# A change to a kernel

A Trainium2 kernel in Tile. Each change is traced through the code before it is run; then its result is given, and at the end why.

## The inputs

From the reference program:

~~~python
D_MODEL = 1024
BATCH = 1
SEQ = 512
DEPTH = 1
CTX_LEN = 256
GRID_W = 64
S5_WIDTH = D_MODEL // 4
S5_CH_PER_GROUP = 16
S5_GROUPS = S5_WIDTH // S5_CH_PER_GROUP
S5_STATE = 64
CONV_HEAD_DIM = 64
CONV_WIDTH = D_MODEL - S5_WIDTH
CONV_HEADS = CONV_WIDTH // CONV_HEAD_DIM
CONV_ROW_WIDTH = CONV_WIDTH // 2
CONV_TAPS = 3
D_MIX = S5_WIDTH + CONV_WIDTH
D_IN_PROJ = S5_WIDTH + 3 * CONV_WIDTH
N_EXPERT_GROUPS = 4
EXPERTS_PER_GROUP = 4
N_EXPERTS = N_EXPERT_GROUPS * EXPERTS_PER_GROUP
TOP_K_IN_GROUP = 2
D_EXPERT = D_MODEL // 2
N_MOD = 6
RMS_EPS = 1e-6
DT_MIN = 1e-3
DT_MAX = 1e-1
kernel_name = 'hybrid_s5_shortconv_hmoe_prefix_dit'
~~~

The reference program's inputs, by name, type and shape:

~~~text
x: float32 [1, 512, 1024]
c: float32 [1, 1024]
ctx: float32 [1, 256, 1024]
c_ctx: float32 [1024]
w_mod: float32 [1, 1024, 6144]
b_mod: float32 [1, 6144]
norm1_g: float32 [1, 1024]
norm2_g: float32 [1, 1024]
w_in: float32 [1, 1024, 2560]
s5_lambda_re: float32 [1, 2, 16, 64]
s5_lambda_im: float32 [1, 2, 16, 64]
s5_log_dt: float32 [1, 2, 16]
s5_b_re: float32 [1, 2, 16, 64, 16]
s5_b_im: float32 [1, 2, 16, 64, 16]
s5_c_re: float32 [1, 2, 16, 16, 64]
s5_c_im: float32 [1, 2, 16, 16, 64]
s5_d: float32 [1, 256]
w_glu: float32 [1, 256, 256]
b_glu: float32 [1, 256]
conv_w: float32 [1, 3, 768]
w_out: float32 [1, 1024, 1024]
router_group_w: float32 [1, 1024, 4]
router_group_b: float32 [1, 4]
router_expert_w: float32 [1, 1024, 16]
router_expert_b: float32 [1, 16]
expert_w1: float32 [1, 16, 1024, 512]
expert_w3: float32 [1, 16, 1024, 512]
expert_w2: float32 [1, 16, 512, 1024]
final_g: float32 [1024]
~~~

## The kernel

This version passes the check below. Parts that the changes do not touch are left out, as marked.

~~~python
from contextlib import ExitStack
import concourse.bass as bass
import concourse.tile as tile
from concourse import mybir
from concourse._compat import with_exitstack
F32 = mybir.dt.float32
F32R = mybir.dt.float32r
BF = mybir.dt.bfloat16
I32 = mybir.dt.int32
AF = mybir.ActivationFunctionType
OP = mybir.AluOpType
KB = 256
CAP = 96
# ... lines 14 to 19 left out
):
    nc = tc.nc
    V, S, P, T, D = nc.vector, nc.scalar, nc.gpsimd, nc.tensor, nc.sync
    X_AXIS = mybir.AxisListType.X
    def dump(name, ap):
        if dbg is not None and name in dbg:
            D.dma_start(dbg[name], ap)
# ... lines 27 to 35 left out
    psp = ctx_.enter_context(tc.tile_pool(name="psp", bufs=1, space=bass.MemoryType.PSUM))
    drp = ctx_.enter_context(tc.tile_pool(name="drp", bufs=1, space=bass.MemoryType.DRAM))
    made = {}
    def at(kb, shape, part=128, dt=F32):
        n = 1
        for q in shape:
            n *= q
        off = int(round(kb * 1024))
        assert off + 4 * n <= AR_KB * 1024, (kb, shape)
        key = (off, n, dt)
        if key not in made:
            made[key] = nc.alloc_sbuf_tensor_at(f"b{off}_{n}_{len(made)}", [128, n], dt, offset=base + off).ap()
        a = made[key][0:part]
        if len(shape) == 1:
            return a
        names = "abcdef"[:len(shape)]
        kw = {names[i]: shape[i] for i in range(1, len(shape))}
        return a.rearrange(f"p ({' '.join(names)}) -> p {' '.join(names)}", **kw)
    def atr(kb, shape, part=128):
        return at(kb, shape, part, F32R)
# ... lines 56 to 60 left out
    bank = [psp.tile([128, 512], F32, name=f"bank{i}") for i in range(8)]
    groups = {"a": [0, 1, 2, 3], "v": [4, 7], "s": [5, 6], "c": [0, 1, 2], "m": [4, 7], "w": list(range(8)),
              "e": list(range(7)), "t": [7]}
    bctr = {g: 0 for g in groups}
    def nb(g="w"):
        b = bank[groups[g][bctr[g] % len(groups[g])]]
        bctr[g] += 1
        return b
    def ct(shape, dt, name):
        return cst.tile(shape, dt, name=name)
    def mm(o, l, r, start, stop):
        T.matmul(o, l, r, start=start, stop=stop)
# ... lines 73 to 86 left out
    vec = at(R_ODD, [128], part=16)
    vec2 = at(R_ODD + 0.5, [128], part=44)
    XC = [at(R_X + 4 * i, [1024]) for i in range(4)] + [at(R_HC + 4 * i, [1024]) for i in range(2)]
    wm_slot = [at(R_RING + 4 * i, [2, 512]) for i in range(8)]
    R2 = at(R_ODD + 1, [128], part=32)
    LD = ct([128, 2, 8], F32, "LD")
    Bt = at(R_SM, [2, 2, 8, 16])
    Braw, Crr = (at(q, [2, 2048], part=16) for q in (R_MINT, R_W))
    def x_rows(o, i):
        for j in range(2):
            D.dma_start(o[j * 64:(j + 1) * 64], dap(x, (2 * i + j) * 1024, [[8192, 64], [1, 1024]]))
    def load_mod(q):
        D.dma_start(wm_slot[q % 8], dap(w_mod, q % 8 * 128 * 6144 + q // 8 * 512, [[6144, 128], [1024, 2], [1, 512]]))
    def load_x(i):
        x_rows(XC[i], i)
    def load_c(i):
        for j in range(4):
            D.dma_start(XC[4 + i][j * 32:(j + 1) * 32], dap(ctx, (4 * i + j) * 1024, [[8192, 32], [1, 1024]]))
# ... lines 105 to 110 left out
    P.iota(jp, pattern=[[1, 128]], base=0, channel_multiplier=-1)
# ... lines 112 to 134 left out
    def w_load(t, off):
        D.dma_start(t, dap(w_in, off, [[2560, 128], [2560 * 128, 8], [1, 128]]))
# ... lines 137 to 150 left out
    ident = ct([128, 128], F32, "ident")
    V.tensor_scalar(ident, jp, 0.0, None, op0=OP.is_equal)
    tri = ct([128, 128], BF, "tri")
    V.tensor_scalar(tri, jp, 0.0, None, op0=OP.is_gt)
    ones_b = ct([128, 128], BF, "ones_b")
# ... lines 156 to 161 left out
    def tr(o, i, n=None):
        n = i.partition_size() if n is None else n
        T.transpose(o, i, ident[0:n, 0:n])
# ... lines 165 to 170 left out
        V.tensor_scalar(o.bitcast(I32), v[0].bitcast(I32), 1, None, op0=OP.logical_shift_right)
# ... lines 172 to 180 left out
    b = nb("s")
# ... lines 182 to 191 left out
    V.tensor_add(sel, ident[:, 0:2], ident[:, 32:34])
    V.tensor_add(sel, sel, ident[:, 64:66])
    V.tensor_add(sel, sel, ident[:, 96:98])
    selb = ct([98, 1], F32, "selb")
    V.tensor_add(selb, sel[0:98, 0:1], ident[0:98, 97:98])
# ... lines 197 to 202 left out
    def mod_pair(half, kp):
        if kp == 0:
            mb[:] = [nb("v"), nb("v")]
        for s in range(2):
            for k in (2 * kp, 2 * kp + 1):
                mm(mb[s][group(k)], scp[:, k], wm_slot[k][:, s], k < 4, k >= 4)
# ... lines 209 to 214 left out
    def mod_columns(half):
        b = nb("v")
        for s in range(2):
            for m4 in range(4):
                mm(b[:, (s * 4 + m4) * 2:(s * 4 + m4) * 2 + 2], mrow[:, half, s, m4 * 128:(m4 + 1) * 128], sel, True, True)
        hs = slice(half * 4, half * 4 + 4)
        for s in range(2):
            V.tensor_add(modT[:, s * 8 + half * 4:s * 8 + half * 4 + 4],
                         b[:, s * 8:s * 8 + 8].rearrange("p (m s) -> p m s", s=2),
                         vT[:, 16 + s * 8 + half * 4:20 + s * 8 + half * 4, None].to_broadcast([128, 4, 2]))
        V.scalar_tensor_tensor(Asc[:, hs], modT[:, 8 + half * 4:12 + half * 4], 1.0,
                               vT[:, 32 + half * 4:36 + half * 4, None].to_broadcast([128, 4, 2]),
# ... lines 227 to 232 left out
        V.tensor_scalar(n, xc, 1.4426950408889634, MAGIC, op0=OP.mult, op1=OP.add)
# ... lines 234 to 237 left out
        V.tensor_scalar(q, r, cs[6], None, op0=OP.mult)
        for k in range(5, -1, -1):
            V.scalar_tensor_tensor(q, q, cs[k], r, op0=OP.add, op1=OP.mult)
        V.tensor_scalar(n, n, 127.0, 0.0, op0=OP.add, op1=OP.max)
        V.tensor_scalar(xc.bitcast(I32), n, 8388608.0, None, op0=OP.mult)
        V.scalar_tensor_tensor(o, q, 1.0, xc, op0=OP.add, op1=OP.mult)
    def vsincos(so, co, th, t):
        k, r, r2, ps_, pc_, q = t
        V.tensor_scalar(k, th, 0.6366197723675814, MAGIC, op0=OP.mult, op1=OP.add)
# ... lines 247 to 252 left out
        V.scalar_tensor_tensor(ps_, ps_, 0.0, r2, op0=OP.add, op1=OP.mult)
        V.scalar_tensor_tensor(ps_, ps_, -1.6666654611e-1, r2, op0=OP.add, op1=OP.mult)
        V.scalar_tensor_tensor(ps_, ps_, 1.0, r, op0=OP.add, op1=OP.mult)
        yield
        V.tensor_scalar(pc_, r2, 2.443315711809948e-5, -1.388731625493765e-3, op0=OP.mult, op1=OP.add)
        V.scalar_tensor_tensor(pc_, pc_, 0.0, r2, op0=OP.add, op1=OP.mult)
        V.scalar_tensor_tensor(pc_, pc_, 4.166664568298827e-2, r2, op0=OP.add, op1=OP.mult)
        V.scalar_tensor_tensor(pc_, pc_, -0.5, r2, op0=OP.add, op1=OP.mult)
        V.tensor_scalar(pc_, pc_, 1.0, None, op0=OP.add)
        V.tensor_scalar(q, k, 0.25, -0.375, op0=OP.mult, op1=OP.add)
        V.tensor_scalar(q, q, MAGIC, None, op0=OP.add)
        V.tensor_scalar(q, q, -MAGIC, None, op0=OP.add)
        V.scalar_tensor_tensor(q, q, -4.0, k, op0=OP.mult, op1=OP.add)
        V.tensor_scalar(r, q, 1.0, None, op0=OP.is_equal)
        V.scalar_tensor_tensor(r2, q, 3.0, r, op0=OP.is_equal, op1=OP.add)
# ... lines 268 to 271 left out
        V.tensor_scalar(k, q, 2.0, None, op0=OP.is_ge)
        V.tensor_scalar(k, k, -2.0, 1.0, op0=OP.mult, op1=OP.add)
        V.tensor_mul(so, so, k)
        V.scalar_tensor_tensor(k, q, 2.0, r, op0=OP.is_equal, op1=OP.add)
# ... lines 276 to 299 left out
    def s5_turn_lam():
        b = nb("s")
        tr(b[:, 0:32], R2)
        V.tensor_copy(lam, b[:, 0:32].rearrange("p (r d) -> p r d", r=2))
    def s5_turn(dst):
        b = nb("s")
        for ri in range(2):
            for h in range(16):
                i_ = Crr[:, ri, h * 128:h * 128 + 128] if dst else Braw[:, ri, h::16]
                T.transpose(b[:, (ri * 16 + h) * 16:(ri * 16 + h) * 16 + 16], i_, ident[0:16, 0:16])
# ... lines 310 to 312 left out
    def s5_small():
        vexp(dt, LD.rearrange("p a b -> p (a b)"), t16[0:4])
        V.tensor_mul(al, lam, dt[:, None, :].to_broadcast([128, 2, 16]))
# ... lines 316 to 324 left out
        for lo, n, m in ((2, 1, 1), (3, 2, 2), (5, 4, 4)):
            sh = [128, 16, n]
            cmul(V, apw[:, 0, :, lo:lo + n], apw[:, 1, :, lo:lo + n],
                 apw[:, 0, :, 1:1 + n], apw[:, 1, :, 1:1 + n],
                 apw[:, 0, :, m:m + 1].to_broadcast(sh), apw[:, 1, :, m:m + 1].to_broadcast(sh),
# ... lines 330 to 363 left out
        qb = [qf[:, i, :, None].to_broadcast([128, 16, 16]) for i in range(2)]
# ... lines 365 to 377 left out
    def s5_input(d):
# ... lines 379 to 383 left out
        pw = [apw[:, ri, gs, sl][:, :, :, None].to_broadcast(sh) for ri in range(2)]
        bv = [bb[:, ri, gs, :][:, :, None, :].to_broadcast(sh) for ri in range(2)]
        yield from cmul_steps(MinT[d][:, 0], MinT[d][:, 1], pw[0], pw[1], bv[0], bv[1], mt1, mt2, 2.4)
    def s5_input_turned(d):
        for ri in range(2):
            for g4 in range(2):
                b = nb("s")
# ... lines 391 to 393 left out
    def s5_phasors():
# ... lines 395 to 397 left out
        while n < 96:
            m = min(n - 1, 96 - n)
            sh = [128, 16, m]
            cmul(V, W[:, 0, :, n:n + m], W[:, 1, :, n:n + m], W[:, 0, :, 1:m + 1], W[:, 1, :, 1:m + 1],
                 W[:, 0, :, n - 1:n].to_broadcast(sh), W[:, 1, :, n - 1:n].to_broadcast(sh),
# ... lines 403 to 405 left out
    def s5_output(d):
        ct1 = at(R_TMP, [4, 9, 16])
        ct2 = at(R_TMP + 2.25, [4, 9, 16])
        for q in range(2):
# ... lines 410 to 413 left out
            pw = [apw[:, ri, gs, sl][:, :, :, None].to_broadcast(sh) for ri in range(2)]
            cv_ = [CT[:, d, ri, gl][:, :, None, :].to_broadcast(sh) for ri in range(2)]
            yield from cmul_steps(CA[:, d, 0, gl], CA[:, d, 1, gl], pw[0], pw[1], cv_[0], cv_[1], ct1, ct2, 1.4)
    bbd = [at(R_SM + 2 * d, [2, 8, 32]) for d in range(2)]
    Kt = at(R_MINT, [8, 15, 16], part=32)
    kd = ct([32, 16], F32, "kd")
    kb = at(R_ODD + 2.5, [8, 16], part=32)
    jk = ct([32, 16], I32, "jk")
    m0 = ct([32, 16], F32, "m0")
    def s5_inside(d):
        if d == 0:
            P.iota(jk, pattern=[[1, 16]], base=16, channel_multiplier=-1)
            V.tensor_scalar(kd, jk, 0.0, None, op0=OP.is_equal)
            V.tensor_scalar(m0, jk, 16.0, None, op0=OP.is_equal)
            V.tensor_add(kd, kd, m0)
            V.tensor_mul(kb, kd[:, None, :].to_broadcast([32, 8, 16]), dcol[:, :, None].to_broadcast([32, 8, 16]))
# ... lines 430 to 436 left out
    def s5_inside_mm(d):
        for g4 in range(2):
            b = nb("s")
            for g in range(4):
                gp = g4 * 4 + g
                for ri in range(2):
                    mm(b[0:32, g * 128:(g + 1) * 128], bbd[d][:, ri, gp],
# ... lines 444 to 481 left out
    def turned_rows(i):
        for g in range(2):
            b = nb("a")
# ... lines 485 to 507 left out
    b = nb("s")
# ... lines 509 to 542 left out
    def row_load(n, to=None, e=D):
        if n < 24 or to is not None:
            q, k2 = n // 4, n % 4
            e.dma_start(mslot[n % 3] if to is None else to,
                        dap(w_mod, 2 * k2 * 128 * 6144 + 2048 + q * 512, [[6144, 128], [6144 * 128, 2], [1, 512]]))
# ... lines 548 to 551 left out
    ul, uc = [bank[5], bank[6]], bank[4]
# ... lines 553 to 555 left out
    for n in range(3):
        row_load(n)
# ... lines 558 to 567 left out
    for k2 in range(4):
        b = nb("a")
        for k in range(2):
            for i in range(2):
                tr(b[:, k * 256 + i * 128:k * 256 + (i + 1) * 128], XC[4 + i][:, (2 * k2 + k) * 128:(2 * k2 + k + 1) * 128])
        for k in range(2):
            q = 2 * k2 + k
# ... lines 575 to 596 left out
    def block_mm(i):
        b = zb[i] = nb("c")
# ... lines 599 to 627 left out
    def s5_drive(h):
        if h == 0:
            S.activation(U[:, :, 0:64], U[:, :, 96:160], AF.Copy)
        for gp in range(4 * h, 4 * h + 4):
            b = nb("s")
            for d in range(2):
                for ri in range(2):
                    for g in range(2):
# ... lines 636 to 638 left out
                        mm(b[g * 64:(g + 1) * 64, o:o + 96], Min[:, d, ri, gp, g * 64:(g + 1) * 64], rhs, True, True)
# ... lines 640 to 644 left out
    def s5_scan(d):
# ... lines 646 to 656 left out
        S.activation(T2, r8[:, d * 8:d * 8 + 8, None].to_broadcast([128, 8, 96]), AF.Copy)
# ... lines 658 to 660 left out
        V.tensor_tensor_scan(f2(vR), f2(T2), f2(T1), 0.0, op0=OP.mult, op1=OP.add)
        yield 2.1
        V.tensor_tensor_scan(f2(vI), f2(T2), f2(T3), 0.0, op0=OP.mult, op1=OP.add)
# ... lines 664 to 685 left out
    def s5_rows(g4):
        b = nb("s")
        for g in range(4):
            gp = g4 * 4 + g
            o = b[:, g * 128:(g + 1) * 128]
            for d in range(2):
                for ri in range(2):
                    mm(o, Sbd[:, d, ri, gp], CA[:, d, ri, gp, 1 - d:9 - d].rearrange("p a b -> p (a b)"),
                       d == 0 and ri == 0, False)
            for gg in range(2):
                mm(b[gg * 64:(gg + 1) * 64, g * 128:(g + 1) * 128], U[:, gg * 8 + gp, 96:160],
# ... lines 697 to 708 left out
    def s5_gelu_turned():
        for j4 in range(2):
            b = nb("s")
# ... lines 712 to 714 left out
    def s5_glu():
        for mo in range(2):
            b = nb("s")
            for ki in range(2):
                mm(b, wg[:, ki, mo * 128:(mo + 1) * 128], gT[:, ki].rearrange("p j c -> p (j c)"), ki == 0, ki == 1)
# ... lines 720 to 726 left out
    def row_unit(u, slots=None):
        q, k4 = u // 2, u % 2
        if k4 == 0:
            rowb[0] = nb("m")
        for k2 in range(2):
            sl = mslot[(2 * u + k2) % 3] if slots is None else slots[k2]
            for k in (4 * k4 + 2 * k2, 4 * k4 + 2 * k2 + 1):
                mm(rowb[0][group(k)], sc[:, k:k + 1].to_broadcast([128, 32]), sl[:, k % 2], k < 4, k >= 4)
            if slots is None:
                row_load(2 * u + k2 + 3)
    def row_sum(q):
        S.activation(acc[q][0:97], rowb[0][0:97], AF.Copy)
    def row_wide(q):
        b = nb("m")
        mm(b, selb.to_broadcast([98, 128]), acc[q][0:98], True, True)
        if q // 2 == 2:
            V.scalar_tensor_tensor(acc[q], b, 1.0, g2, op0=OP.add, op1=OP.mult)
            if q == 4:
                D.dma_start(g2, dap(norm2_g, 512, [[0, 128], [1, 512]]))
        else:
            S.activation(acc[q], b, AF.Copy)
    def mod_rows():
        for u in range(12):
            if u % 2 == 0 and u:
                row_wide(u // 2 - 1)
            row_unit(u)
            if u % 2:
                row_sum(u // 2)
            yield
        row_wide(5)
        yield
    td = drp.tile([640, 1024], F32, name="td")
    yd = drp.tile([640, 1024], F32, name="yd")
    tab = drp.tile([6 * CAP * 16, 4], I32, name="tab")
    colF = ct([128, 4], F32, "colF")
    P.iota(colF, pattern=[[128, 4]], base=0, channel_multiplier=1, allow_small_or_imprecise_dtypes=True)
    eI = ct([128, 16], F32, "eI")
    P.iota(eI, pattern=[[1, 16]], base=0, channel_multiplier=0, allow_small_or_imprecise_dtypes=True)
    dec = ct([128, 4], F32, "dec")
    P.iota(dec, pattern=[[-1, 4]], base=4, channel_multiplier=0, allow_small_or_imprecise_dtypes=True)
    slotI = ct([128, CAP], F32, "slotI")
    P.iota(slotI, pattern=[[1, CAP]], base=0, channel_multiplier=0, allow_small_or_imprecise_dtypes=True)
    dumpF = ct([128, 1], F32, "dumpF")
# ... lines 770 to 776 stand in the diff
    V.tensor_copy(Dt[:, :, :, 2], tileF)
    wr = ct([128, 8, 20], F32, "wr")
    wr_g = at(197, [2, 16])
    wr_e = at(197.25, [2, 64])
    P.dma_start(wr_g, dap(router_group_w, 0, [[16, 128], [2048, 2], [1, 16]]))
    P.dma_start(wr_e, dap(router_expert_w, 0, [[64, 128], [8192, 2], [1, 64]]))
    V.tensor_copy(wr[:, :, 0:4], wr_g.rearrange("p h (j n) -> p (h j) n", j=4))
    V.tensor_copy(wr[:, :, 4:20], wr_e.rearrange("p h (j n) -> p (h j) n", j=4))
    def chunk(q):
        return slice(q // 4 * 512 + q % 4, q // 4 * 512 + 512, 4)
# ... lines 787 to 794 stand in the diff
             [:, k2 % 2 * 2:k2 % 2 * 2 + 2], [2, 512]) for src in (expert_w1, expert_w3) for k2 in range(4)] for e in range(16)] + [[]]
    w2 = [[(expert_w2[0, e, k * 128:(k + 1) * 128], [1024]) for k in range(4)] for e in range(16)]
    AHEAD, LEAD, REST = 6, 3, 2
    pieces += w13[0] + w2[0] + w13[1][0:LEAD]
    for e in range(1, 16):
        pieces += w13[e][LEAD:8] + w13[e + 1][0:LEAD]
        if e < 14:
            pieces += w2[e]
        elif e == 14:
            pieces += w2[14][0:4 - REST]
        else:
            pieces += w2[14][4 - REST:4] + w2[15]
    n_load = [0]
    n_split = [0]
    def load_to(n):
        while n_load[0] <= min(n, len(pieces) - 1):
            src, sh = pieces[n_load[0]]
            d = D.dma_start(at(ring[n_load[0] % len(ring)], sh), src)
            loads.append(d)
            if n_load[0] >= 22:
                after(d, loads[n_load[0] - 6], "few loads in flight")
            n_load[0] += 1
    loads = []
    def split_to(n):
        while n_split[0] <= min(n, len(pieces) - 1):
            m = n_split[0]
            sh = pieces[m][1]
            r = ring[m % len(ring)]
            split(at(r, sh), atr(hps[m % len(hps)], sh), atr(r, sh))
            n_split[0] += 1
    XR = [at(80 + 4 * i, [1024]) for i in range(4)]
# ... lines 826 to 835 left out
    psb = [[bank[4 + i] for i in range(4)], [bank[i] for i in range(4)]]
    lgb = bank[6]
    def wo_load(n):
        if n < 16:
            h, k = todo[n]
            D.dma_start(wor[n % NWO], w_out[0, k * 128:(k + 1) * 128, h * 512:(h + 1) * 512])
# ... lines 842 to 861 left out
    def columns_of_rows():
        rowp = (accp[2], accp[1])
        b = bank[3]
        for j in range(2):
            for k in range(8):
                tr(b[:, j * 8 + k:j * 8 + k + 1], rowp[j][0:1, chunk(k)])
        V.tensor_copy(AST.rearrange("p a b -> p (a b)"), b[:, 0:16])
        V.tensor_mul(wrA, wr, AST[:, 0, :, None].to_broadcast([128, 8, 20]))
        for k in range(8):
            mm(b[:, 32:52], AST[:, 1, k:k + 1].to_broadcast([128, 128]), wr[:, k], k == 0, k == 7)
# ... lines 872 to 901 left out
    for q in range(4):
        D.dma_start(accp[q][97:98, :], dap(b_mod, 2048 + q * 1024, [[1024, 1], [1, 1024]]))
    for i in range(1, 18):
# ... lines 905 to 907 left out
        if i == 3:
            D.dma_start(g2, dap(norm2_g, 0, [[0, 128], [1, 512]]))
# ... lines 910 to 925 left out
    groups["s"] = [0, 1, 2]
# ... lines 927 to 930 left out
    for i in range(4):
        x_rows(XR[i], i)
    zt = at(187, [1024])
    zb = zt.bitcast(BF)
    P.memset(zt, 0.0)
    P.dma_start(yd[512:640, :], zt)
    P.dma_start(td[512:640, :], zt)
    for n in range(8):
# ... lines 939 to 945 left out
        if n:
            load_to(n - 1)
    assert not tasks
    Mb = ct([128, 4, 16], BF, "Mb")
    OF = ct([128, 4, 2, 4, 4], F32, "OF")
    RM = ct([128, 4, 16], F32, "RM")
    G12 = ct([128, 4, 2], F32, "G12")
    ss2 = ct([128, 2, 4], F32, "ss2")
    rs = ct([128, 4], F32, "rs")
    rst = ct([128, 16], F32, "rst")
    tTs = [at(187 + 2 * i, [4, 128]) for i in range(4)]
    junk2 = at(144, [256]).bitcast(BF)
    def add_x(i, h):
        r = slice(h * 512, h * 512 + 512)
        if h == 0:
            t = at(102 + 2 * (i % 2), [512])
            V.tensor_mul(t, psb[h][i], mx2[h])
            V.tensor_add(XR[i][:, r], t, XR[i][:, r])
        else:
            V.tensor_add(XR[i][:, r], psb[h][i], XR[i][:, r])
    def x_squares(i, h):
        S.activation(junk2, XR[i][:, h * 512:h * 512 + 512], AF.Square, accum_out=ss2[:, h, i:i + 1])
    def x_turned(i, h):
        r = slice(h * 512, h * 512 + 512)
        b = bank[(4, 5, 7)[i % 3] if h == 0 or i < 3 else 0]
        for k in range(4):
            tr(b[:, k * 128:(k + 1) * 128], XR[i][:, chunk(h * 4 + k)])
        if h == 0:
            x_squares(i, h)
        D.dma_start(yd[i * 128:(i + 1) * 128, r], XR[i][:, r])
        if h == 0 or i % 2:
            S.activation(flat(tTs[i]), b, AF.Copy)
        else:
            V.tensor_copy(flat(tTs[i]), b)
    def logits(i, h):
# ... lines 981 to 994 stand in the diff
    wo_parts(11)
    T.matmul(lgb, zb[:, 0:128], zb[:, 0:512], start=True, stop=False, skip_group_check=True)
    x_turned(0, 0)
    wo_mm(9)
    add_x(3, 0)
    for n in range(10, 16):
        if n < 13:
            x_turned(n - 9, 0)
        wo_parts(n + 2)
        wo_mm(n)
        if n < 14:
            logits(n - 10, 0)
# ... lines 1007 to 1013 stand in the diff
    for i in range(4):
# ... lines 1015 to 1038 stand in the diff
    def top(val, oh, mx, w):
        sh = list(val.shape)
        bc = lambda q: q[:, :, :, None].to_broadcast(sh)
        V.reduce_max(mx, val, axis=X_AXIS)
        V.tensor_tensor(oh, val, bc(mx), op=OP.is_equal)
        V.tensor_mul(oh, oh, dec[:, None, None, :].to_broadcast(sh))
        V.reduce_max(w, oh, axis=X_AXIS)
        V.tensor_tensor(oh, oh, bc(w), op=OP.is_equal)
    gs1, gp_, dm = (ct([128, 4], F32, q) for q in ("gs1", "gp_", "dm"))
    pe, w4, m2 = (ct([128, 4, 4], F32, q) for q in ("pe", "w4", "m2"))
    m1, w5 = (ct([128, 4, 5], F32, q) for q in ("m1", "w5"))
    oh1 = at(196.5, [4, 5, 4])
    oh2, e2 = (at(197 + q / 4, [4, 4, 4]) for q in range(2))
    l5 = lg.rearrange("p i (g e) -> p i g e", g=5)
    top(l5, oh1, m1, w5)
    ohg, oh1, gl, eg = oh1[:, :, 0], oh1[:, :, 1:5], l5[:, :, 0], l5[:, :, 1:5]
    gm, m1 = m1[:, :, 0:1], m1[:, :, 1:5]
    V.scalar_tensor_tensor(e2, oh1, -1e30, eg, op0=OP.mult, op1=OP.add)
    top(e2, oh2, m2, w4)
    for k, oh in enumerate((oh1, oh2)):
        V.tensor_mul(OF[:, :, k], oh, ohg[:, :, :, None].to_broadcast([128, 4, 4, 4]))
    of = OF.rearrange("p i k g e -> p i k (g e)")
    V.tensor_add(Mb, of[:, :, 0], of[:, :, 1])
    b = bank[7]
    mm(b[:, 0:64], tri, Mb.rearrange("p i e -> p (i e)"), True, False)
    for q in range(3):
        for i in range(q + 1, 4):
# ... lines 1066 to 1076 stand in the diff
    sil, hh, hT_h, hT_l = 32, 34, 144, 145.5
    def gather(e):
# ... lines 1079 to 1085 stand in the diff
        P.indirect_dma_start(out=yd[:, :], out_offset=bass.IndirectOffsetOnAxis(ap=ix, axis=0),
                             in_=src, in_offset=None, bounds_check=639, oob_is_err=True, compute_op=OP.add)
    st = {}
    def columns(e, h):
        if e > 15:
            return
        xg = at(XG, [1024], part=CAP)
        b = st["x", e, h] = nb()
        for k in range(4):
            q = h * 4 + k
            tr(b[:, k * CAP:(k + 1) * CAP], xg[:, chunk(q)])
    def parts(e, h):
        if e > 15:
            return
        z = st["x", e, h][:, 0:4 * CAP].rearrange("p (a b) -> p a b", a=4)
        split(z, atr(XHs[e % 2], [8, CAP])[:, h * 4:h * 4 + 4], atr(XLs[e % 2], [8, CAP])[:, h * 4:h * 4 + 4])
    def first_parts(h):
        z = at(XLs[0], [8, CAP])[:, h * 4:h * 4 + 4]
        for k in range(3, -1, -1):
            q = 4 * h + k
            S.activation(z[:, k], X0[h][:, k * CAP:(k + 1) * CAP], AF.Identity, scale=AST[:, 0, q:q + 1],
                         bias=AST[:, 1, q:q + 1])
        split(z, atr(XHs[0], [8, CAP])[:, h * 4:h * 4 + 4], atr(XLs[0], [8, CAP])[:, h * 4:h * 4 + 4])
    n_used = [0]
    cntI = ct([128, 17], I32, "cntI")
    def gates(part):
        if part == 0:
            V.tensor_sub(pe, gl, gm.to_broadcast([128, 4, 4]))
            S.activation(pe, pe, AF.Exp)
            V.reduce_sum(gs1, pe, axis=X_AXIS)
            V.reciprocal(gp_, gs1)
            V.tensor_sub(w4, m2, m1)
            V.tensor_mul(w4, w4, ohg)
            V.reduce_sum(dm, w4, axis=X_AXIS)
            S.activation(dm, dm, AF.Exp)
            return
        g1, g2_ = G12[:, :, 0], G12[:, :, 1]
        V.tensor_scalar(g1, dm, 1.0, None, op0=OP.add)
        V.reciprocal(g1, g1)
        V.tensor_mul(g1, g1, gp_)
        V.tensor_mul(g2_, g1, dm)
        G = ct([128, 4, 2], F32, "G")
        V.tensor_copy(G, G12)
        for q in range(3):
            V.tensor_copy(Dg[:, :, :, q], G)
            if q < 2:
                V.tensor_sub(G, G, Dg[:, :, :, q])
    def slots(D_, n, o, b_):
        b = at(o, [8 * 16 * n // 2]).bitcast(BF).rearrange("p (j e f) -> p j e f", j=8, e=16)
        V.tensor_tensor(b, OF.rearrange("p i k g e -> p (i k) (g e)")[:, :, :, None].to_broadcast([128, 8, 16, n]),
                        D_.rearrange("p i k f -> p (i k) f")[:, :, None, :].to_broadcast([128, 8, 16, n]), op=OP.mult)
        s_ = b_[0:CAP, 0:16 * n]
        for j in range(8):
# ... lines 1139 to 1145 stand in the diff
        V.tensor_copy(cntF[:, 0:16], b[:, 0:16])
        V.reduce_max(cntF[:, 16:17], cntF[:, 0:16], axis=X_AXIS)
        V.tensor_copy(cntI, cntF)
    def used():
        n_used[0] += 1
        load_to(n_used[0] + len(ring) - 1)
        split_to(n_used[0] + AHEAD - 1)
    def piece(q=0):
        n = n_used[0] + q
        sh = pieces[n][1]
        return atr(hps[n % len(hps)], sh), atr(ring[n % len(ring)], sh)
    def up_(e, w, k2):
        if e > 15:
            return
        if k2 == 0:
            st["h", e, w] = nb()
        b = st["h", e, w]
        XH, XL = atr(XHs[e % 2], [8, CAP]), atr(XLs[e % 2], [8, CAP])
        wh, wl = piece()
        for kk in range(2):
            k = 2 * k2 + kk
            mm3(b[0:CAP], XH[:, k], XL[:, k], wh[:, kk], wl[:, kk], k == 0, k == 7)
    def gated(e):
        S.activation(at(sil, [512], part=CAP), st["h", e, 0][0:CAP], AF.Silu)
    def hidden(e):
        s_, h_ = at(sil, [512], part=CAP), at(hh, [512], part=CAP)
        V.tensor_mul(h_, s_, st["h", e, 1][0:CAP])
    def ht(e):
        p = (hT_h, hT_l) if e < 15 else (XHs[0], XHs[0] + 1.5)
        return [atr(q, [4, CAP]) for q in p]
    def hidden_t(e):
        h_ = at(hh, [512], part=CAP)
        b = nb()
        for k in range(4):
            tr(b[:, k * CAP:(k + 1) * CAP], h_[:, k * 128:(k + 1) * 128])
        split(b[:, 0:4 * CAP].rearrange("p (a b) -> p a b", a=4), *ht(e))
    def down(e, k, hs=(0, 1)):
        if k == 0 and hs[0] == 0:
            st["y", e] = [nb(), nb()]
        yb = st["y", e]
        hH, hL = ht(e)
        wh, wl = piece(k if len(hs) == 1 else 0)
        for h in hs:
            r = slice(h * 512, h * 512 + 512)
            mm3(yb[h][0:CAP], hH[:, k], hL[:, k], wh[:, r], wl[:, r], k == 0, k == 3)
    def rows(e, hs=(0, 1)):
        if e < 0:
            return
        yb = st["y", e]
        yt = at(YO if e < 15 else XG, [1024], part=CAP)
        for h in hs:
            r = slice(h * 512, h * 512 + 512)
# ... lines 1198 to 1203 stand in the diff
    V.reduce_sum(rk, em, axis=X_AXIS)
# ... lines 1205 to 1244 stand in the diff
    yH, yl = ([atr(fr[q], [1024], part=CAP) for q in p] for p in ((12, 5), (13, 6)))
    oT = [atr(q, [4, 128], part=CAP) for q in (fr[14], 195)]
    yf = [at(fr[8 + q], [1024]) for q in range(4)]
    ss3 = ct([128, 2, 4], F32, "ss3")
    rs3 = ct([128, 4], F32, "rs3")
    t3 = ct([128, 2, 4], F32, "t3")
    eps4 = ct([128, 1], F32, "eps4")
    P.memset(eps4, 4e-6)
    half = [slice(h * 512, h * 512 + 512) for h in range(2)]
    def final_loads():
        for i in range(4):
            D.dma_start(yL_[i], yd[i * 128:(i + 1) * 128, :])
    def final_parts(e, h):
        yt, r = at(YO if e < 15 else XG, [1024], part=CAP), half[h]
        S.activation(yH[e - 14][:, r], yt[:, r], AF.Copy)
        V.tensor_sub(yl[e - 14][:, r], yt[:, r], f32(yH[e - 14][:, r]))
    def places(e):
        for i in range(4):
            V.tensor_scalar(OH0[i], slotI, RM[:, i, e:e + 1], None, op0=OP.is_equal)
    def places_turned(e):
        b = nb()
        for i in range(4):
            tr(b[0:CAP, i * 128:(i + 1) * 128], OH0[i])
        S.activation(oT[e - 14].rearrange("p a b -> p (a b)"), b[0:CAP], AF.Copy)
    def placed(h):
        for i in range(4):
            b = st["f", i, h] = nb()
            for e in range(2):
                mm(b, oT[e][:, i], yH[e][:, half[h]], e == 0, False)
                mm(b, oT[e][:, i], yl[e][:, half[h]], False, e == 1 and (i, h) not in by_pe)
    by_pe = ((3, 0), (3, 1))
    def added(i, h):
        if (i, h) in by_pe:
            mm(st["f", i, h], ident, yL_[i][:, half[h]], False, True)
        else:
            V.tensor_add(yL_[i][:, half[h]], yL_[i][:, half[h]], st["f", i, h])
    def total(i, h):
        return st["f", i, h] if (i, h) in by_pe else yL_[i][:, half[h]]
    def squared(i, h):
        S.activation(at(fr[7], [512]), total(i, h), AF.Square, accum_out=ss3[:, h, i:i + 1])
    def rooted(q):
        c = slice(2 * q, 2 * q + 2)
        V.tensor_add(ss3[:, 0, c], ss3[:, 0, c], ss3[:, 1, c])
        S.activation(rs3[:, c], ss3[:, 0, c], AF.Sqrt, scale=4.0 / 1024, bias=eps4)
        V.tensor_scalar(t3[:, 0, c], ss3[:, 0, c], -4.0 / 1024, -4e-6, op0=OP.mult, op1=OP.add)
    def root(q):
        c = slice(2 * q, 2 * q + 2)
        o, v, a = rs3[:, c], t3[:, 0, c], t3[:, 1, c]
        V.reciprocal(o, o)
        V.tensor_mul(a, o, o)
        V.tensor_mul(a, a, v)
        V.scalar_tensor_tensor(o, a, 3.0, o, op0=OP.add, op1=OP.mult)
    def store(i, y, r):
        for j in range(2):
            (D, S)[j].dma_start(dap(out, (2 * i + j) * 1024 + r.start, [[8192, 64], [1, r.stop - r.start]]),
                                y[j * 64:(j + 1) * 64, r])
    def done(i, h, e):
        r, c = half[h], slice(i, i + 1)
        if e is V:
# ... lines 1304 to 1318 stand in the diff
        up_(0, 1, 0)
        gated(0)
# ... lines 1321 to 1369 stand in the diff
            used()
            parts(e + 1, 1)
            up_(e, 1, 3)
            hidden(e)
            used()
            up_(e + 1, 0, 0)
            used()
            up_(e + 1, 0, 1)
            hidden_t(e)
            used()
            up_(e + 1, 0, 2)
            used()
            down(e, 0)
            used()
            down(e, 1)
            used()
            down(e, 2)
            used()
            down(e, 3)
            used()
            if e == 8:
                places_turned(15)
        up_(14, 0, 3)
        columns(15, 0)
        used()
        columns(15, 1)
        gather(16)
        up_(14, 1, 0)
        rows(13)
        places(14)
        gated(14)
# ... lines 1401 to 1413 left out
        after(D.dma_start(fg, dap(final_g, 0, [[0, 128], [1, 1024]])), loads[-1], "the weights come first")
        up_(15, 0, 1)
        places_turned(14)
        hidden_t(14)
# ... lines 1418 to 1420 left out
        down(14, 0)
        used()
        down(14, 1)
# ... lines 1424 to 1436 left out
        down(14, 2)
        hidden_t(15)
        n_used[0] += 1
        down(14, 3)
# ... lines 1441 to 1443 left out
        for k in range(4):
            down(15, k, (0,))
# ... lines 1446 to 1449 left out
        for k in range(4):
            down(15, k, (1,))
# ... lines 1452 to 1480 left out
    with tc.If(nmax > CAP):
        add_rows(at(YO, [1024], part=CAP), idx[:, 14:15])
        add_rows(at(XG, [1024], part=CAP), idx[:, 15:16])
        ini = at(YO, [6, 16, 4], part=CAP, dt=I32)
        P.memset(ini, 0)
        P.iota(ini[:, :, :, 0], pattern=[[0, 6], [0, 16]], base=512, channel_multiplier=1)
        D.dma_start(tab.rearrange("(q s e) f -> s q (e f)", q=6, e=16), ini.rearrange("p q e f -> p q (e f)"))
# ... lines 1488 to 1491 left out
        for i in range(4):
            V.scalar_tensor_tensor(re, RM[:, i], 16.0, eI, op0=OP.mult, op1=OP.add)
            V.tensor_mul(em2, OF[:, i].rearrange("p k g e -> p k (g e)"), re[:, None, :].to_broadcast([128, 2, 16]))
            V.reduce_sum(df, em2, axis=X_AXIS)
            V.tensor_copy(dsti[:, i], df)
            V.tensor_copy(rec[:, i, :, 0], colF[:, i:i + 1].to_broadcast([128, 2]))
            V.tensor_copy(rec[:, i, :, 1].bitcast(F32), G12[:, i])
            for k in range(2):
                P.indirect_dma_start(out=tab[:, :], out_offset=bass.IndirectOffsetOnAxis(ap=dsti[:, i, k:k + 1], axis=0),
                                     in_=rec[:, i, k], in_offset=None)
        with tc.For_i(0, 16, 1) as e:
            ne = nc.values_load(cntI[0:1, bass.ds(e, 1)], min_val=0, max_val=512)
            with tc.If(ne > CAP):
                with tc.For_i(1, 6, 1) as q:
                    rq = ct([CAP, 4], I32, "rq")
                    D.dma_start(rq, tab.rearrange("(q s e) f -> q s e f", q=6, e=16)
                                [bass.ds(q, 1), :, bass.ds(e, 1)].rearrange("q s e f -> (q s) (e f)"))
                    xg = at(XG, [1024], part=CAP)
                    P.indirect_dma_start(out=xg, out_offset=None, in_=td[:, :],
# ... lines 1511 to 1513 left out
                    for k in range(8):
                        b = nb()
                        tr(b[:, 0:CAP], xg[:, chunk(k)])
                        V.tensor_copy(XT[:, k], b[:, 0:CAP])
                    hb = [nb(), nb()]
                    wt = at(XHs[0], [2, 512])
                    for b, src in zip(hb, (expert_w1, expert_w3)):
                        for k2 in range(4):
                            D.dma_start(wt, src[0, bass.ds(e, 1), k2 // 2 * 512:(k2 // 2 + 1) * 512]
                                        .rearrange("o (p j) f -> p (o j) f", j=4)[:, k2 % 2 * 2:k2 % 2 * 2 + 2])
                            for kk in range(2):
                                mm(b[0:CAP], XT[:, 2 * k2 + kk], wt[:, kk], k2 + kk == 0, k2 + kk == 4)
                    s_, h_ = at(sil, [512], part=CAP), at(hh, [512], part=CAP)
                    S.activation(s_, hb[0][0:CAP], AF.Silu)
                    V.tensor_mul(h_, s_, hb[1][0:CAP])
                    b = nb()
# ... lines 1530 to 1533 left out
                    yt = at(YO, [1024], part=CAP)
                    yb = [nb(), nb()]
                    wt2 = at(XHs[0], [1024])
                    for k in range(4):
                        D.dma_start(wt2, expert_w2[0, bass.ds(e, 1), k * 128:(k + 1) * 128].rearrange("o p f -> (o p) f"))
                        for h in range(2):
                            mm(yb[h][0:CAP], hT[:, k], wt2[:, h * 512:h * 512 + 512], k == 0, k == 3)
# ... lines 1541 to 1544 left out
        for i in range(4):
            D.dma_start(yL_[i], yd[i * 128:(i + 1) * 128, :])
# ... lines 1547 to 1581 left out
~~~

## The check

Each version is built for the chip and then run in the instruction-level simulator with its race detector on. The run must end, and the outputs must be finite and agree with the reference within bounds. A version can fail by a data race, a semaphore race, a deadlock, NaN or inf, wrong values, a read of memory that it has not written, or a refusal by the build. The simulator fills memory that was never written with NaN and refuses most reads of bytes that still belong to an earlier tile. Tile gives a tile its slot at its first write; tiles of one tag take their slots in the order in which the code first writes them, while other ready work may be reordered; a deadlock over slots is found when the kernel is built.

## Change 1, to the kernel above

~~~diff
--- before.py
+++ after.py
@@ -770,7 +770,7 @@
     P.iota(dumpF, pattern=[[0, 1]], base=512, channel_multiplier=1, allow_small_or_imprecise_dtypes=True)
     tileF = ct([128, 4, 2], F32, "tileF")
     P.iota(tileF, pattern=[[1, 4], [0, 2]], base=0, channel_multiplier=0, allow_small_or_imprecise_dtypes=True)
-    Dt = ct([128, 4, 2, 6], BF, "Dt")
+    Dt = ct([128, 4, 2, 3], BF, "Dt")
     Dg = ct([128, 4, 2, 3], BF, "Dg")
     P.memset(Dt, 1.0)
     V.tensor_copy(Dt[:, :, :, 1], colF[:, 0:1, None].to_broadcast([128, 4, 2]))
@@ -787,8 +787,8 @@
     rb = ct([128, 20], F32, "rb")
     P.dma_start(rb[:, 0:4], dap(router_group_b, 0, [[0, 128], [1, 4]]))
     P.dma_start(rb[:, 4:20], dap(router_expert_b, 0, [[0, 128], [1, 16]]))
-    ring = [0, 4, 8, 12, 16, 20, 24, 28, 64, 68, 72, 76, 163, 175, 167, 179, 171, 183]
-    ring += [147, 151, 155, 159, 108, 112, 191, 40] + [48, 52, 56, 60] + [80, 84, 88, 92]
+    ring = [0, 4, 8, 12, 16, 20, 24, 28, 163, 175, 167, 179, 171, 183, 147, 151, 155, 159]
+    ring += [64, 68, 72, 76, 108, 112, 191, 40] + [48, 52, 56, 60] + [80, 84, 88, 92]
     hps = [116, 120, 124, 128, 132, 136, 140]
     pieces = []
     w13 = [[(src[0, e, k2 // 2 * 512:(k2 // 2 + 1) * 512].rearrange("(p j) f -> p j f", j=4)
@@ -981,14 +981,16 @@
         for k in range(4):
             T.matmul(lgb[:, i * 32:i * 32 + 20], tTs[i][:, k], wrA[:, h * 4 + k], start=False, stop=h == 1 and k == 3,
                      skip_group_check=True)
-    late = [[at(q, [2, 512]) for q in (108, 112)], [at(q, [2, 512]) for q in (136, 140)]]
+    late = [[at(q, [2, 512]) for q in p] for p in ((108, 112), (136, 140), (64, 68), (72, 76))]
     def late_load(u, e):
         for k2 in range(2):
-            row_load(2 * u + k2, late[u % 2][k2], e)
+            row_load(2 * u + k2, late[u - 12][k2], e)
     add_x(0, 0)
     add_x(1, 0)
     late_load(12, D)
     late_load(13, D)
+    late_load(14, D)
+    late_load(15, D)
     wo_parts(10)
     wo_mm(8)
     add_x(2, 0)
@@ -1007,7 +1009,7 @@
         if n > 10:
             split_to(n - 11)
         if n < 15:
-            load_to(n - 3)
+            load_to(min(n - 3, 7))
     for i in range(4):
         add_x(i, 1)
         x_squares(i, 1)
@@ -1015,24 +1017,18 @@
         x_turned(i, 1)
     for i in range(4):
         logits(i, 1)
-    load_to(15)
+    load_to(17)
     for u in (12, 13):
-        row_unit(u, late[u % 2])
-        late_load(u + 2, P)
+        row_unit(u, late[u - 12])
     row_sum(6)
-    row_wide(6)
+    for u in (14, 15):
+        row_unit(u, late[u - 12])
+    row_sum(7)
     def busy(n):
         for _ in range(n):
             mm(bank[3], ones_b, ones_f.bitcast(BF)[:, None, 0:256].to_broadcast([128, 2, 256]), True, True)
-    busy(4)
     V.tensor_add(ss2[:, 0], ss2[:, 0], ss2[:, 1])
     rsqrt(rs, ss2[:, 0], rst)
-    rsp = ct([128, 4], F32, "rsp")
-    P.tensor_copy(rsp, rs)
-    for q in range(3):
-        P.tensor_copy(Dt[:, :, :, 3 + q], rsp[:, :, None].to_broadcast([128, 4, 2]))
-        if q < 2:
-            P.tensor_sub(rsp, rsp, Dt[:, :, 0, 3 + q])
     lg = ct([128, 4, 20], F32, "lg")
     V.tensor_mul(lg, lgb[:, 0:128].rearrange("p (i n) -> p i n", i=4)[:, :, 0:20], rs[:, :, None].to_broadcast([128, 4, 20]))
     V.tensor_add(lg, lg, crow[:, None, :].to_broadcast([128, 4, 20]))
@@ -1066,11 +1062,13 @@
             mm(b[:, i * 16:i * 16 + 16], ones_b, Mb[:, q], False, q == 2)
     V.tensor_scalar(RM, Mb, -4096.0, 4096.0, op0=OP.mult, op1=OP.add)
     V.tensor_add(RM, RM, b[:, 0:64].rearrange("p (i e) -> p i e", i=4))
+    row_wide(6)
+    row_wide(7)
     X0 = [bank[0], bank[1]]
     gate = ct([CAP, 16], F32, "gate")
     idx = ct([CAP, 16], I32, "idx")
     OH0 = [ct([128, CAP], F32, f"OH0{i}") for i in range(4)]
-    groups["w"] = [2, 3, 6, 7, 4, 5, 0, 1]
+    groups["w"] = [3, 6, 7, 4, 5, 0, 1, 2]
     bctr["w"] = 0
     XG, YO = 187, 36
     XHs, XLs = [96, 102], [99, 105]
@@ -1079,7 +1077,7 @@
         if e > 15:
             return
         xg = at(XG, [1024], part=CAP)
-        return P.indirect_dma_start(out=xg, out_offset=None, in_=(td if e else yd)[:, :],
+        return P.indirect_dma_start(out=xg, out_offset=None, in_=td[:, :],
                              in_offset=bass.IndirectOffsetOnAxis(ap=idx[:, e:e + 1], axis=0),
                              bounds_check=639, oob_is_err=True)
     def add_rows(src, ix):
@@ -1139,7 +1137,7 @@
             mm(s_, Aoh[:, j], b[:, j].rearrange("p e f -> p (e f)"), j == 0, j == 7)
         return s_.rearrange("p (e f) -> p e f", f=n)
     def counts():
-        b = bank[4]
+        b = nb()
         for q in range(4):
             mm(b[:, 0:16], ones_b, Mb[:, q], q == 0, q == 3)
         cntF = ct([128, 17], F32, "cntF")
@@ -1198,6 +1196,8 @@
             V.scalar_tensor_tensor(yt[:, r], yb[h][0:CAP], gate[:, e:e + 1], mx5[h][0:CAP], op0=OP.mult, op1=OP.mult)
         if e < 14:
             add_rows(yt, idx[:, e:e + 1])
+    for i in range(4):
+        V.tensor_scalar(OH0[i], slotI, RM[:, i, 0:1], rs[:, i:i + 1], op0=OP.is_equal, op1=OP.mult)
     rk = ct([128, 4, 2], F32, "rk")
     em = at(195, [4, 2, 16])
     V.tensor_mul(em, of, RM[:, :, None, :].to_broadcast([128, 4, 2, 16]))
@@ -1205,40 +1205,30 @@
     Aoh = at(195, [4 * CAP]).bitcast(BF).rearrange("p (j s) -> p j s", j=8)
     V.tensor_tensor(Aoh, slotI[:, None, :].to_broadcast([128, 8, CAP]),
                     rk.rearrange("p i k -> p (i k)")[:, :, None].to_broadcast([128, 8, CAP]), op=OP.is_equal)
-    busy(8)
-    sl3 = slots(Dt, 6, 32, bank[5])
-    slt = ct([CAP, 16, 6], F32, "slt")
+    def first_columns(h):
+        for k in range(4):
+            for i in range(4):
+                mm(X0[h][:, k * CAP:(k + 1) * CAP], XR[i][:, chunk(4 * h + k)], OH0[i], i == 0, i == 3)
+    first_columns(0)
+    gates(0)
+    sl3 = slots(Dt, 3, 32, bank[5])
+    first_columns(1)
+    slt = ct([CAP, 16, 3], F32, "slt")
     V.tensor_copy(slt, sl3)
     idf = ct([CAP, 16], F32, "idf")
     V.scalar_tensor_tensor(idf, slt[:, :, 2], 128.0, slt[:, :, 1], op0=OP.mult, op1=OP.add)
     V.tensor_scalar(slt[:, :, 0], slt[:, :, 0], dumpF[0:CAP], dumpF[0:CAP], op0=OP.mult, op1=OP.subtract)
     V.tensor_sub(idx, idf, slt[:, :, 0])
-    gather(0)
-    rs0 = ct([CAP, 1], F32, "rs0")
-    dg = at(34, [CAP], part=CAP)
-    V.tensor_add(rs0, slt[:, 0, 3:4], slt[:, 0, 4:5])
-    V.tensor_add(rs0, rs0, slt[:, 0, 5:6])
-    V.tensor_scalar(dg, ident[0:CAP, 0:CAP], rs0, None, op0=OP.mult)
-    busy(20)
     def token(i):
         V.scalar_tensor_tensor(XA[i], XR[i], rs[:, i:i + 1], accp[2], op0=OP.mult, op1=OP.mult)
         V.tensor_add(XA[i], XA[i], accp[1])
         D.dma_start(td[i * 128:(i + 1) * 128, :], XA[i])
+    load_to(24)
+    first_parts(0)
     token(0)
+    first_parts(1)
     token(1)
     token(2)
-    xg = at(XG, [1024], part=CAP)
-    for q in range(8):
-        mm(X0[q // 4][:, q % 4 * CAP:(q % 4 + 1) * CAP], xg[:, chunk(q)], dg, True, True)
-    for u in (14, 15):
-        row_unit(u, late[u % 2])
-    first_parts(0)
-    first_parts(1)
-    row_sum(7)
-    token(3)
-    gather(1)
-    gates(0)
-    gates(1)
     fr = [ring[(len(pieces) + q) % len(ring)] for q in range(15)]
     yL_ = [at(fr[q], [1024]) for q in range(4)]
     fg = at(fr[4], [1024])
@@ -1304,15 +1294,14 @@
             V.scalar_tensor_tensor(yf[i][:, r], total(i, h), rs3[:, c], fg[:, r], op0=OP.mult, op1=OP.mult)
         if h:
             store(i, yf[i], slice(0, 1024))
-    load_to(len(ring) - 1)
     if True:
         split_to(AHEAD - 1)
         up_(0, 0, 0)
+        token(3)
         used()
         up_(0, 0, 1)
         used()
         up_(0, 0, 2)
-        row_wide(7)
         used()
         up_(0, 0, 3)
         used()
@@ -1321,49 +1310,58 @@
         used()
         up_(0, 1, 1)
         used()
+        gather(1)
         up_(0, 1, 2)
         used()
         up_(0, 1, 3)
         hidden(0)
+        used()
+        hidden_t(0)
+        down(0, 0)
+        used()
+        down(0, 1)
+        used()
+        down(0, 2)
         columns(1, 0)
+        used()
         columns(1, 1)
-        used()
-        hidden_t(0)
         gather(2)
-        down(0, 0)
-        used()
-        down(0, 1)
         parts(1, 0)
-        used()
-        down(0, 2)
+        down(0, 3)
         parts(1, 1)
         used()
-        down(0, 3)
-        used()
-        gt = slots(Dg, 3, 32, nb())
-        V.tensor_copy(slt[:, :, 0:3], gt)
-        V.tensor_add(gate, slt[:, :, 0], slt[:, :, 1])
-        V.tensor_add(gate, gate, slt[:, :, 2])
-        counts()
         up_(1, 0, 0)
         used()
         up_(1, 0, 1)
         used()
+        gates(1)
         up_(1, 0, 2)
         used()
         for e in range(1, 14):
             if e == 8:
                 places(15)
             up_(e, 0, 3)
-            columns(e + 1, 0)
+            if e == 1:
+                gt = slots(Dg, 3, 32, nb())
+                V.tensor_copy(slt[:, :, 0:3], gt)
+                V.tensor_add(gate, slt[:, :, 0], slt[:, :, 1])
+                V.tensor_add(gate, gate, slt[:, :, 2])
+                counts()
+            if e > 1:
+                columns(e + 1, 0)
             used()
-            columns(e + 1, 1)
-            gather(e + 2)
+            if e > 1:
+                columns(e + 1, 1)
+                gather(e + 2)
             up_(e, 1, 0)
             rows(e - 1)
             gated(e)
             used()
             up_(e, 1, 1)
+            if e == 1:
+                columns(2, 0)
+                columns(2, 1)
+                gather(3)
             used()
             parts(e + 1, 0)
             up_(e, 1, 2)
~~~

### Trace

1. The hunks in order.
   - `Dt` goes from 6 to 3 columns.
   - The ring is permuted: positions 8–17 become 163,175,167,179,171,183,147,151,155,159, and 18–21 become 64,68,72,76.
   - `late` gets four pairs, and u=14,15 load early on D.
   - `load_to` is capped at 7 in the wo loop, then `load_to(17)`.
   - Row units 14 and 15 move forward. One `busy` call and the `rsp` columns go.
   - `row_wide(6)`/`(7)` follow RM, and the "w" bank order changes.
   - `gather` reads only `td`, and `counts` takes `nb()`.
   - `OH0` is written with rs. `first_columns` replaces gather(0) and `dg`, and the other `busy` calls go.
   - `load_to(24)` is added; `load_to(len(ring) - 1)` goes.
   - token(3), gather(1..3), gates(1), the Dg slots and columns(1), (2) move.

2. `Dt`. `P.memset(Dt, 1.0)` covers all three columns; column 1 gets colF and column 2 tileF. Do any reads of columns 3–5 survive? `slots(Dt, 3, 32, bank[5])` broadcasts a 3-wide last dim, its output is 16*3 = 48 columns, and `slt` is [CAP,16,3]. The readers use indices 0, 1, 2 only. `rs0`, the sole reader of 3:6, is deleted. Shapes agree.

3. Ring length: 18 + 8 + 4 + 4 = 34, as before, with no address twice. len(pieces) = 128 + 64 = 192, and 192 % 34 = 22, so `fr` starts at position 22: 108,112,191,40,48,52,56,60,80,84,88,92,0,4,8. Positions 22–33 and 0–2 are unchanged, so the final buffers stay put.

4. Late loads. `row_load(2*u+k2, late[u-12][k2])`: u=12 gives n=24,25 at 108,112; u=13 n=26,27 at 136,140; u=14 n=28,29 at 64,68 with q=7; u=15 n=30,31 at 72,76. `row_unit` takes `slots[k2]` and sl[:, k % 2], k=4*k4+2*k2+..., which matches q=7, quarters 0..3. Does a weight land there first? The wo loop stops at piece 7 (28), and `load_to(17)` reaches only 159. Pieces 18–21 come with `load_to(24)`, after both row units in program order. The split high halves at that time are pieces 0..4, hps 116..132, clear of 136 and 140. Whether an older tenant of 64–80 is still needed by wo_mm(8..14) depends on lines left out; the old code overwrote 64 only after wo_mm(11). No printed line shows such a tenant.

5. `load_to(17)` now also fills 171, 183 and 147–159 before the tokens. Old code filled these after token(3). Is a later user printed there? `junk2` is 144–145, hT 144–147 (145.5+1.5), tTs 187–195. XA and accp are placed in lines left out, so they cannot be checked. `load_to(24)` stops before 40 and 48–60, and those, with 80–92, wait for the first used(), after token(3). That is consistent with XA or accp there, but it is not proof.

6. `load_to(24)` before the tokens: 64–76 and 108, 112 follow the row units; 191–195 follows tTs, whose last reader is logits. XR at 80–96 is read by first_columns and token(0..3). The first used() calls `load_to(34)`, which writes 80–92 and slot 0. token(3) stands before that used(), and piece 0 was consumed by up_(0,0,0). XR is read before its overwrite.

7. PSUM for row units. Unit 12 takes a bank from {4,7}, unit 14 the other, as row_wide(6) no longer sits between them. row_sum(6) and row_sum(7) read each. Then the tri product uses bank 7 and RM reads it, before the two row_wide calls take 4 and 7. `acc[6]`, `acc[7]` are full before rows(0) reads mx5. Nothing is overwritten unread.

8. `OH0[i]` = (slotI == RM[:, i, 0]) * rs. Both pointer scalars are [128,1] fp32; the Trainium skill's VectorE page asks that two such scalars share a dtype, and they do. RM, rs and slotI are written earlier. `first_columns`: lhsT XR[i][:, chunk] is [128 tokens,128], rhs OH0 [128,96], output [128,96] at k*96, at most 384 columns. The value is XR·rs at the slot, and an empty slot gives 0; the old gather read the zero rows of yd there. Four groups per bank run in turn; the Trainium skill's PSUM page says a start clears bits over the bank and not data, so finished neighbours keep their sums. `first_parts` then applies AST as before. OH0 is rewritten at e=8 or later, after these reads.

9. Aoh at 195–196.5 must last until slots(Dg) at e=1. `em` is read before it, `oh1` begins at 196.5, the ring's 191 ends at 195, and oT[1] at 195 is written at e=8. It lasts. slots(Dg) writes 32–32.75 inside `sil` 32–34: hidden(0) has read sil, and gated(1) comes after slots. gates(0) precedes gates(1), which writes Dg before slots(Dg). `gate` is ready before rows(0).

10. Banks by nb with [3,6,7,4,5,0,1,2].
    - Expert 0: h00=3, h01=6, hidden_t(0)=7, y0=4,5, columns(1)=0,1, h10=2.
    - e=1: slots 3 (gated(0) has read it), counts 6 (hidden(0) has read it), h11=7 (split done), rows(0) reads 4,5, then columns(2)=4,5. up_(2,0,0)=0 (parts(1,0) done), hidden_t(1)=1, y1=2,3 (gated(1) and the slt copy are done).
    - e=2: columns(3)=6,7, with hidden(1) having read 7; h21=4 after parts(2,0).
    - Middle trip: seven banks (eight at e=8, with `places_turned(15)`), and h(e+1,0) sees six later takes before gated (seven after e=8). Under eight. X0 in 0 and 1 is read by first_parts before columns(1) takes them.

11. Gathers and pieces. token(0..3) write td before gather(1). XG: gather(1), columns(1), gather(2), then at e=1 columns(2) and gather(3), at e=2 columns(3) and gather(4). None is skipped, and parts(2,0) follows columns(2). used() count for expert 0: eight ups and four downs, 12, matching w13[0]+w2[0]; three more for up_(1,0,0..2) match LEAD=3.

12. Could queue D stall for ever? Loads 18–24 wait on row units and logits, and token stores come behind them. Loads 25–34 wait on tokens and on up_(0,0,0), which needs pieces 0 and first_parts only. Every wait points back in the program, so there is no cycle. The removed `busy` products only wrote bank 3, which nothing printed reads afterwards before h00 starts it anew.

13. Weighing. No fault follows from the printed lines. The riskiest new access is the early fill of ring addresses 147–159 and 64–76, whose earlier tenants are partly unseen. For the printed tenants, token(3) placed before the first used() closes the XR case, and the cap `load_to(min(n - 3, 7))` closes the late slots. The forecast is a pass.

Verdict before the run: it passes the check (chance of passing: 77 in 100).

### Result

The version passed the check. It also gave the right result on a Trainium2 chip.

## Why change 1 passed

A near version read memory that it had not written, or went out of bounds:

~~~text
RuntimeError: Attempt to read data for sbuf tensor b139264_1024_170_2097 (id: 225) accessed memory that's potentially conflicting with
  - b139264_1024_202_2548 (line 47, id: 280)
~~~

From that version to this one (the hunks that bear on the fault; 6 others are left out):

~~~diff
--- before.py
+++ after.py
@@ -788,6 +788,6 @@
     P.dma_start(rb[:, 0:4], dap(router_group_b, 0, [[0, 128], [1, 4]]))
     P.dma_start(rb[:, 4:20], dap(router_expert_b, 0, [[0, 128], [1, 16]]))
-    ring = [0, 4, 8, 12, 16, 20, 24, 28, 64, 68, 72, 76, 163, 175, 167, 179, 171, 183]
-    ring += [147, 151, 155, 159, 108, 112, 191, 40] + [48, 52, 56, 60] + [80, 84, 88, 92]
+    ring = [0, 4, 8, 12, 16, 20, 24, 28, 163, 175, 167, 179, 171, 183, 147, 151, 155, 159]
+    ring += [64, 68, 72, 76, 108, 112, 191, 40] + [48, 52, 56, 60] + [80, 84, 88, 92]
     hps = [116, 120, 124, 128, 132, 136, 140]
     pieces = []
@@ -982,12 +982,14 @@
             T.matmul(lgb[:, i * 32:i * 32 + 20], tTs[i][:, k], wrA[:, h * 4 + k], start=False, stop=h == 1 and k == 3,
                      skip_group_check=True)
-    late = [[at(q, [2, 512]) for q in (108, 112)], [at(q, [2, 512]) for q in (136, 140)]]
+    late = [[at(q, [2, 512]) for q in p] for p in ((108, 112), (136, 140), (64, 68), (72, 76))]
     def late_load(u, e):
         for k2 in range(2):
-            row_load(2 * u + k2, late[u % 2][k2], e)
+            row_load(2 * u + k2, late[u - 12][k2], e)
     add_x(0, 0)
     add_x(1, 0)
     late_load(12, D)
     late_load(13, D)
+    late_load(14, D)
+    late_load(15, D)
     wo_parts(10)
     wo_mm(8)
@@ -1008,5 +1010,5 @@
             split_to(n - 11)
         if n < 15:
-            load_to(n - 3)
+            load_to(min(n - 3, 7))
     for i in range(4):
         add_x(i, 1)
@@ -1016,9 +1018,11 @@
     for i in range(4):
         logits(i, 1)
-    load_to(15)
+    load_to(17)
     for u in (12, 13):
-        row_unit(u, late[u % 2])
-        late_load(u + 2, P)
+        row_unit(u, late[u - 12])
     row_sum(6)
+    for u in (14, 15):
+        row_unit(u, late[u - 12])
+    row_sum(7)
     def busy(n):
         for _ in range(n):
@@ -1220,4 +1224,5 @@
         V.tensor_add(XA[i], XA[i], accp[1])
         D.dma_start(td[i * 128:(i + 1) * 128, :], XA[i])
+    load_to(24)
     first_parts(0)
     token(0)
@@ -1291,11 +1295,9 @@
         if h:
             store(i, yf[i], slice(0, 1024))
-    load_to(len(ring) - 1)
     if True:
         split_to(AHEAD - 1)
         up_(0, 0, 0)
-        used()
         token(3)
-        gather(1)
+        used()
         up_(0, 0, 1)
         used()
@@ -1314,14 +1317,9 @@
         hidden(0)
         used()
-        for u in (14, 15):
-            row_unit(u, late[u % 2])
-        row_sum(7)
         hidden_t(0)
-        gates(1)
         down(0, 0)
         used()
         down(0, 1)
         used()
-        row_wide(7)
         down(0, 2)
         columns(1, 0)
~~~

The easiest break was the life of `late[1]`, the F32 buffers at 136 and 140. Address 136 is also `hps[5]`, which `split` writes through `atr` as a second tensor.

Here `row_unit(u, late[u - 12])` reads 136 for u = 13 before any split of piece 5. The wo loop stops at `split_to(4)`, so the highest `hps` used is 132; `split_to(AHEAD - 1)` reaches piece 5 later. Units 14 and 15 have their own slots, 64–76, which the ring reaches only with `load_to(24)`, after all four units.

The near version reused `late[u % 2]` and ran units 14 and 15 after `hidden(0)`. By then `split_to(AHEAD - 1)` had written 136, so unit 15 read overwritten rows. The message fits: 139264 is 136 × 1024, and two tensors overlap there. That the reader is unit 15 is likely; the message names no instruction.

Its unit 14 slots, 108 and 112, are ring positions 22 and 23, already refilled by `load_to(len(ring) - 1)`. They share one `at` key, so likely no conflict would be flagged, only wrong numbers.

The rule is in the message: the simulator refuses most reads that touch bytes another tensor has since taken. The addresses are in the code.

The trace in hindsight. The forecast was right. Step 4 decided it: "pieces 0..4, hps 116..132, clear of 136 and 140" is the exact margin the near version lost, and it also places pieces 18–21 after the row units. One clause is false: step 13 says the cap `load_to(min(n - 3, 7))` closes the late slots. Without the cap the wo loop would reach only pieces 8–11, which the new ring puts at 163, 175, 167 and 179; the late slots are closed by the permutation, which moves 64–76 to positions 18–21, and by `load_to(17)` stopping short of them. Step 13 ranks the 147–159 and 64–76 fills as riskiest; the 136 alias, closed in step 4, was the proven danger. Steps 4, 5 and 7 lean on left-out lines: earlier tenants of 64–80, the places of `XA` and `accp`, and what `mx5` names. The pass settles those for the simulator, and the chip run gave the right result too.

To carry over. When a consumer of a hand-placed buffer moves, or its slots are reused, list every other view at that address and compare the first later write, here `split_to` into `hps[5]` and ring loads, with the last read.
